# A change to a kernel

A Trainium2 kernel in raw Bass. Each change is traced through the code before it is run; then its result is given, and at the end why.

## The inputs

From the reference program:

~~~python
D_MODEL = 1024
BATCH = 1
SEQ = 128
DEPTH = 2
DEC_BATCH = 1
DEC_SEQ = 512
PAST_LEN = 128
GRID_W = 64
N_EVEN = (DEPTH + 1) // 2
N_ODD = DEPTH // 2
N_ATTN_LAYERS = N_EVEN
N_MOD = 6
EPS = 1e-6
CONV_WIDTH = 512
CONV_KERNEL = 31
N_HEADS = 8
N_KV_HEADS = 2
HEAD_DIM = 64
ATTN_WIDTH = N_HEADS * HEAD_DIM
KV_WIDTH = N_KV_HEADS * HEAD_DIM
Q_BLOCK = 128
ROPE_THETA = 10000.0
FOURIER_GROUPS = 4
FOURIER_GROUP_DIM = 128
FOURIER_WIDTH = FOURIER_GROUPS * FOURIER_GROUP_DIM
SHORT_WIDTH = 512
SHORT_KERNEL = 3
EVEN_IN = 2 * CONV_WIDTH + ATTN_WIDTH + 2 * KV_WIDTH
EVEN_OUT = CONV_WIDTH + ATTN_WIDTH
ODD_IN = FOURIER_WIDTH + 3 * SHORT_WIDTH
ODD_OUT = FOURIER_WIDTH + SHORT_WIDTH
PEER_HEADS = 8
PEER_KEYS = 128
PEER_EXPERTS = PEER_KEYS * PEER_KEYS
PEER_QDIM = 256
PEER_HALF = PEER_QDIM // 2
PEER_TOPK = 16
PEER_TOKEN_BLOCK = 128
kernel_name = 'hybrid_diffusion_prefix_trunk_step'
~~~

The reference program's inputs, by name, type and shape:

~~~text
x_prompt: float32 [1, 128, 1024]
x_sample: float32 [1, 512, 1024]
cache_k: float32 [1, 1, 128, 2, 64]
cache_v: float32 [1, 1, 128, 2, 64]
c: float32 [1, 1024]
c_ctx: float32 [1024]
w_mod: float32 [2, 1024, 6144]
b_mod: float32 [2, 6144]
norm_mix_g: float32 [2, 1024]
norm_ffn_g: float32 [2, 1024]
w_in_even: float32 [1, 1024, 1792]
w_out_even: float32 [1, 1024, 1024]
conv_dw_w: float32 [1, 31, 512]
conv_dw_b: float32 [1, 512]
conv_ln_g: float32 [1, 512]
conv_ln_b: float32 [1, 512]
q_norm_g: float32 [1, 64]
k_norm_g: float32 [1, 64]
w_in_odd: float32 [1, 1024, 2048]
w_out_odd: float32 [1, 1024, 1024]
short_conv_w: float32 [1, 3, 512]
peer_wq: float32 [2, 1024, 2048]
peer_keys: float32 [2, 8, 2, 128, 128]
peer_u: float32 [2, 16384, 1024]
peer_v: float32 [2, 16384, 1024]
final_norm_g: float32 [1024]
~~~

## The kernel

This version passes the check below. Parts that the changes do not touch are left out, as marked.

~~~python
from contextlib import ExitStack
import numpy as np
import concourse.bass as bass
from concourse import mybir
F32 = mybir.dt.float32
U32 = mybir.dt.uint32
ALU = mybir.AluOpType
ACT = mybir.ActivationFunctionType
AX = mybir.AxisListType.X
P = 128
D = 1024
DC = D // P
HEADS = 8
# ... lines 14 to 16 left out
EPS = 1e-6
NU = 8
NV = 8
NW = 3
# ... lines 21 to 26 stand in the diff
DIAG_AT = (10, 13, 0, 4)
GROUPS = TOPK // 4
NEG = -3.0e38
CONVK = 31
CW_ROWS = CONVK + 3
PAD = CONVK // 2
HD = 64
QK = 640
# ... lines 35 to 37 left out
BLOCKS = {CTX: [0], SMP: [1, 2, 3, 4]}
PARTS = {CTX: ((0, 1),), SMP: ((0, 1), (1, 4))}
MOD_SLICES = ((0, 8), (8, 24))
FIRST_ORDER = ([("wmod", s) for s in range(8)] + [("win", 0), ("win", 2), ("wmod", 8), ("win", 1), ("win", 3), ("wmod", 9),
               ("wmod", 10), ("win", 4), ("win", 5), ("win", 6)] + [("wmod", s) for s in range(11, 24)])
# ... lines 43 to 55 left out
ROWS = HEADS * TOPK
# ... lines 57 to 90 left out
        for q, (lo, hi) in enumerate(PARTS[g]):
# ... lines 92 to 120 left out
def plan_weights():
    order = []
    def mod(part):
# ... lines 124 to 137 left out
        for q, (lo, hi) in enumerate(PARTS[g]):
# ... lines 139 to 151 left out
    for n, entry in enumerate(order):
        key, last, dmas = entry
        slot = n % NWA if n < early else (n - early) % NW
# ... lines 155 to 158 left out
def build(nc, T, outs):
    boxes = plan_boxes()
    weights = plan_weights()
    y_prompt, y_sample, new_k, new_v = outs
    with ExitStack() as ctx:
        def sb(name, shape, dt=F32):
            return ctx.enter_context(nc.sbuf_tensor(name, shape, dt))
        def sem(name):
            return ctx.enter_context(nc.semaphore(name))
        def dram(name, shape):
            return nc.dram_tensor(name, shape, F32, kind="Internal").ap()
        modrow = dram("modrow", [2, 2, 6, D])
# ... lines 171 to 182 left out
        u_ring = sb("u_ring", [P, NU, D])
# ... lines 184 to 186 left out
        h_next, x_seg, g_seg, t_seg = (seg_bufs[:, n, :] for n in range(4))
# ... lines 188 to 214 left out
        CAT = sb("CAT", [P, 4096])
# ... lines 216 to 218 left out
        ps_v = ctx.enter_context(nc.psum_tensor("ps_v", [P, D], F32))
        ps_box = [ctx.enter_context(nc.psum_tensor(f"ps_box{i}", [P, BOX], F32)) for i in range(BOXES)]
        h_cur = ctx.enter_context(nc.psum_tensor("h_cur", [P, D], F32))
# ... lines 222 to 249 left out
        w_landed = [sem(f"w_landed{i}") for i in range(NWA)]
        named = {}
        def S(*key):
            name = "_".join(str(k) for k in key)
            if name not in named:
                named[name] = sem(name)
            return named[name]
        def wait(eng, s, n, use=""):
            if isinstance(n, int):
                if n > 0:
                    eng.wait_ge(s, n)
# ... lines 261 to 274 left out
        class Segments:
# ... lines 276 to 287 left out
            def wait(self, s, n, use):
# ... lines 289 to 293 left out
                self.eng.wait_ge(s, reg)
                self.eng.reg_add(reg, reg, 1)
                self.at[s, use][1] = n.base + 1
            def __exit__(self, *exc):
                for key, (reg, at) in self.at.items():
                    per_seg, first = self.counts[key]
# ... lines 300 to 302 left out
        class Chain:
            def __init__(self, eng, s):
                self.eng, self.s, self.n = eng, s, 0
            def __call__(self, ins):
                self.n += 1
                ins.then_inc(self.s, 1)
                self.eng.wait_ge(self.s, self.n)
            def restart(self):
                self.eng.sem_clear(self.s)
                self.n = 0
        def rate(l, g, name, at=None):
            found = RATES.get((l, g), {}).get(name, 0)
            return found[at] if isinstance(found, tuple) else found
        def stored(eng, l, g, q, h):
            lo, hi = PARTS[g][q]
            eng.wait_ge(S("stage_out", l, g, q, h % 2), 16 * (hi - lo) * (h // 2 + (0 if (l, g) == (0, CTX) else 1)))
        def index(n):
            return n if isinstance(n, int) else n.value()
        def fill(pe, key):
            box, use = boxes[key]
            if use:
                pe.wait_ge(box_free[box], use)
            return ps_box[box]
        def filled(ins, key):
            ins.then_inc(box_ready[boxes[key][0]], 1)
        def take(eng, key):
            box, use = boxes[key]
            eng.wait_ge(box_ready[box], use + 1)
            return ps_box[box]
        def give(ins, key):
            ins.then_inc(box_free[boxes[key][0]], 1)
        def given(eng, key):
            box, use = boxes[key]
            eng.wait_ge(box_free[box], use + 1)
        def slot_view(slot):
            if slot < NW:
                home = w_slots[:, slot, 0:DC * WC]
            elif slot < NW + 4:
                home = v_ring[:, 2 * (slot - NW):2 * (slot - NW) + 2, :].rearrange("p n d -> p (n d)")
            else:
                home = seg_bufs[:, 2 * (slot - NW - 4):2 * (slot - NW - 4) + 2, :].rearrange("p n d -> p (n d)")
            return home.rearrange("p (c n) -> p c n", c=DC)
        def weight(pe, key):
# ... lines 346 to 351 stand in the diff
            slot, _, before = weights[key]
            if before is not None and before[1] is None:
                sp.wait_ge(S("wmod_read", before[0][1]), before[0][2] + 1)
# ... lines 355 to 361 stand in the diff
            return P * len(BLOCKS[g])
        def ht(g):
            return HT[:, 0:8 * tokens(g)].rearrange("p (c t) -> p c t", c=8)
        def cat(b):
            return CAT[:, b * D:(b + 1) * D].rearrange("p (c t) -> p c t", c=8)
        def cat_row(c, lo, hi):
            return CAT[:, lo * D:hi * D].rearrange("p (b c t) -> p c b t", c=8, t=P)[:, c]
        def by_block(ap):
            return ap.rearrange("p (b t) -> p b t", t=P)
        def h2_t(g, q):
            lo, hi = PARTS[g][q]
            home = CAT if (g, q) == (SMP, 0) else HT
# ... lines 374 to 388 left out
        raw = CAT[:, 0:768]
        nrm = CAT[:, 768:768 + QK]
        rot = CAT[:, 1408:1408 + QK]
        kdup = CAT[:, 2048:2304]
        gain = CAT[:, 2304:2304 + QK]
# ... lines 394 to 439 left out
            else:
                home = AR[:, 1280 + 1024 * j:1280 + 1024 * j + (hi - lo) * 256]
            return home.rearrange("p (b j k) -> p b j k", b=hi - lo, j=2)
# ... lines 443 to 468 stand in the diff
            per_seg = {(h_ready, ""): (1, 1), (x_new, ""): (1, 0), (y_new, ""): (1, -5), (x_stored, ""): (16, 0)}
            sp.dma_start(ident[:], T["ident"]).then_inc(const_in, 16)
            def tables_load():
                for dst, src in ((iota16, "iota16"), (rope, "rope"), (dft_ch, "dft_ch")):
                    sp.dma_start(dst[:], T[src]).then_inc(tables_in, 16)
            def cond_in():
# ... lines 475 to 505 stand in the diff
            def mix_in(l, g):
                bc_in(l, g)
                x_in(l, g)
# ... lines 509 to 511 left out
            def x_in(l, g):
                for b in range(3 if (l, g) == (1, SMP) else len(BLOCKS[g])):
                    if l == 1:
                        src = xb[BLOCKS[g][b]]
                    else:
                        src = T["x_prompt" if g == CTX else "x_sample"][0, b * P:(b + 1) * P, :]
                    sp.dma_start(XM[:, b, :], src).then_inc(S("xm_in", l, g), 16)
                if (l, g) == (1, CTX):
                    sp.dma_start(cw_raw[0:3, :], T["short_conv_w"][0]).then_inc(S("cw_in", l, g), 16)
            def even_in(g):
                for s in (0, 2, 1, 3, 4, 5, 6):
                    load_weight(sp, ("win", 0, g, s), T["w_in_even"][0], s * WC)
                    if s == 3:
                        box, use = boxes[("hT", 0, g, 3)]
                        sp.wait_ge(box_ready[box], use + 1)
                        sp.dma_start(raw[:, 512:640], T["cache_k"][0, 0].rearrange("t v d -> t (v d)")).then_inc(S("cache_in"), 16)
                        sp.dma_start(v_t[:, 0, :], T["cache_v"][0, 0].rearrange("t v d -> t (v d)")).then_inc(S("cache_in"), 16)
# ... lines 529 to 532 left out
            def odd_in(g, beside=lambda: None):
# ... lines 534 to 539 left out
                sp.dma_start(dft_t(g), T["dft_ctx" if g == CTX else "dft_smp"]).then_inc(S("dft_in", g), 16)
# ... lines 541 to 576 left out
            def final_in():
                box, use = boxes[("q", 1, SMP, 0, 15)]
                sp.wait_ge(box_ready[box], use + 1)
                sp.dma_start(final_g, T["final_norm_g"].partition_broadcast(P)).then_inc(fg_landed, 16)
# ... lines 581 to 586 left out
            def load_seg(seg, l, g):
                sp.dma_start(x_seg[:, :], xa[index(seg)]).then_inc(seg_landed, 16)
                sp.dma_start(g_seg[:, :], modrow[l, g, 5].partition_broadcast(P)).then_inc(seg_landed, 16)
            def store_seg(seg, l):
# ... lines 591 to 593 left out
                else:
                    wait(sp, y_new, seg - 4)
                    dst = y_prompt[0] if isinstance(seg, int) and seg == 5 else y_sample[0].rearrange("(b p) d -> b p d", p=P)[index(seg - 6)]
                    sp.dma_start(dst, t_seg[:, :]).then_inc(x_stored, 16)
                wait(sp, x_stored, 16 * (seg + 1))
            def segment(seg, l, g, l_before):
                load_h(seg + 1)
                store_seg(seg - 1, l_before)
                load_seg(seg, l, g)
# ... lines 603 to 609 stand in the diff
                    x_in(0, CTX)
                elif (kind, s) == ("wmod", 7):
# ... lines 612 to 628 stand in the diff
            prep(0, CTX, 0)
            mix_in(0, SMP)
            prep_end(0, CTX, 0)
            later_in(0)
            even_in(SMP)
            later_weights(0)
            gate_in(0, SMP)
            wout_in(0, SMP, 0)
# ... lines 637 to 643 stand in the diff
            store_seg(0, 0)
            load_seg(1, 0, SMP)
            later_in(2)
            later_weights(2)
            wout_in(0, SMP, 1)
            later_out(2)
            out_end(0, SMP, 1)
            prep(0, SMP, 1)
            prep_end(0, SMP, 1)
# ... lines 653 to 659 stand in the diff
            out_in(1, CTX, 0)
            prep(1, CTX, 0)
            load_h(5)
            mix_in(1, SMP)
# ... lines 664 to 677 left out
        def _(pool):
            per_seg = {(dots_done, ""): (128, 1 - NU), (vsum_done, ""): (32, -7), (topk_done, ""): (8, 1),
                       (idx_v_done, ""): (8, 0)}
            u_rows = T["peer_u"].rearrange("l e d -> (l e) d")
            v_rows = T["peer_v"].rearrange("l e d -> (l e) d")
            def gather_u(i, h, k):
                wait(pool, dots_done, 16 * i + k - NU + 1)
                pool.indirect_dma_start(out=u_ring[:, k % NU, :], out_offset=None, in_=u_rows,
# ... lines 686 to 733 left out
        def _(pe):
# ... lines 735 to 743 left out
            def rows(n):
                for _ in range(n):
# ... lines 746 to 755 left out
                    if isinstance(seg, int) and seg == 9 and r >= ROWS - TOPK:
                        last_step(r)
                        if r < ROWS - NV:
                            ring = u_ring
# ... lines 760 to 763 left out
                    for half in range(2):
                        for q in range(4):
                            last = nc.tensor.matmul(ps_v[QUARTER * q:QUARTER * q + QUARTER, 512 * half:512 * half + 512],
                                                    w_diag[:, c % GROUPS, q, :],
                                                    ring[:, (r - 3 + q) % NV, 512 * half:512 * half + 512],
# ... lines 769 to 781 left out
                    rows(ROWS - place[1])
                    start(1)
            def cond():
                pe.wait_ge(S("cond_in"), 32)
# ... lines 786 to 815 stand in the diff
            def cw_turn(l, g):
                rows = CW_ROWS if l == 0 else 3
                pe.wait_ge(S("cw_in", l, g), 16 * (4 if l == 0 else 1))
                box = fill(pe, ("cwT", l, g))
                for c in range(4):
                    last = nc.tensor.transpose(box[:, c * rows:(c + 1) * rows], cw_raw[0:rows, c * P:(c + 1) * P],
                                               ident[0:rows, 0:rows])
                filled(last, ("cwT", l, g))
            def turn_h(l, g, name, ready, q=None, part=None):
                for b in range(*(part or ((0, len(BLOCKS[g])) if q is None else PARTS[g][q]))):
                    pe.wait_ge(S(ready, l, g), b + 1)
                    box = fill(pe, (name, l, g, b))
                    src = h_tile(b) if name == "hT" else h2_tile(l, g, b)
                    for c in range(DC):
                        last = nc.tensor.transpose(box[:, c * P:(c + 1) * P], src[:, c * P:(c + 1) * P], ident[:, :])
                    filled(last, (name, l, g, b))
                    rows(rate(l, g, "norm") if q is None else rate(l, g, "norm2", q))
            def proj_t(out, w, col, h):
                for c in range(DC):
                    last = nc.tensor.matmul(out, w[:, c, col:col + P], h[:, c, :], start=(c == 0), stop=(c == DC - 1))
                return last
            def even_a(g, beside=lambda c: None):
                t, nb = tokens(g), len(BLOCKS[g])
                h = ht(g)
                given(pe, ("hT", 0, g, nb - 1))
                for c in range(4):
                    wv = weight(pe, ("win", 0, g, c // 2))
                    wg = weight(pe, ("win", 0, g, 2 + c // 2))
                    box = fill(pe, ("vg", g, c))
                    proj_t(box[:, 512:512 + t], wg, (c % 2) * P, h)
                    filled(proj_t(box[:, 0:t], wv, (c % 2) * P, h), ("vg", g, c))
# ... lines 847 to 926 left out
            def odd_a(g):
# ... lines 928 to 930 left out
                for name, c in ODD_STEPS:
                    box = fill(pe, (name, g, c))
                    first = {"fT": 0, "cv": 4, "gb": 2}[name]
# ... lines 934 to 1072 left out
        def _(act):
# ... lines 1074 to 1085 left out
            def spread_weights(i):
                wait(act, w_done, i + 1, "spread")
                wait(act, diag_done, GROUPS * i, "spread")
                for e in range(4):
                    for q in range(4):
                        dst, src = by_quarter(w_v[:, :], w_tok[:, :], e, q)
                        last = nc.scalar.activation(dst, src, ACT.Copy)
                last.then_inc(w_v_done, 1)
            def spread_indices(i, h):
                wait(act, topk_done, i + 1, "spread")
                wait(act, vsum_done, GROUPS * (i - 1), "spread")
                for e in range(4):
                    for q in range(4):
                        dst, src = by_quarter(idx_v[:, h % 2, :], idx[:, h % 2, :], e, q)
# ... lines 1100 to 1110 left out
            def take_h(seg):
                wait(act, dots_done, 128 * seg, "h")
                wait(act, h_landed, 16 * seg + 16)
                nc.scalar.activation(h_cur[:, :], h_next[:, :], ACT.Copy).then_inc(h_ready, 1)
            def seg_square(seg):
                wait(act, x_new, seg + 1)
                chain(nc.scalar.activation(t_seg[:, :], x_seg[:, :], ACT.Square, accum_out=seg_st[:, 0:1]))
                nc.scalar.activation(seg_st[:, 1:2], seg_st[:, 0:1], ACT.Sqrt, bias=eps[:, 0:1], scale=1.0 / D).then_inc(ss_done, 1)
# ... lines 1119 to 1161 left out
            def small_in():
                act.dma_start(cw_raw[0:CONVK, :], T["conv_dw_w"][0]).then_inc(S("cw_in", 0, CTX), 16)
                for j, name in enumerate(("conv_dw_b", "conv_ln_g", "conv_ln_b")):
                    act.dma_start(cw_raw[CONVK + j:CONVK + j + 1, :], T[name]).then_inc(S("cw_in", 0, CTX), 16)
                for h in range(10):
                    act.dma_start(gain[:, HD * h:HD * (h + 1)],
                                  T["q_norm_g" if h < 8 else "k_norm_g"][0].partition_broadcast(P)).then_inc(S("gain_in", CTX), 16)
            def cw_sb(l, g):
                rows = CW_ROWS if l == 0 else 3
                box = take(act, ("cwT", l, g))
                dst = cw if l == 0 else cw_odd
                act.wait_ge(S("xm_in", l, g), 16 * len(BLOCKS[g]))
                give(nc.scalar.activation(dst, box[:, 0:4 * rows].rearrange("p (c r) -> p c r", c=4), ACT.Copy), ("cwT", l, g))
            def keep_last():
                act.wait_ge(x_new, 5)
                nc.scalar.activation(XM[:, 3, :], x_seg[:, :], ACT.Copy).then_inc(S("x_kept"), 1)
            def norm(l, g, name, q=None, part=None):
# ... lines 1179 to 1187 left out
                for b in range(lo, hi):
# ... lines 1189 to 1191 left out
                    junk = h_tile(b) if q is None else CAT[:, b * D:(b + 1) * D]
                    chain(nc.scalar.activation(junk, XM[:, b, :], ACT.Square, accum_out=st[:, at + b:at + b + 1]))
                    nc.scalar.activation(st[:, at + 4 + b:at + 5 + b], st[:, at + b:at + b + 1], ACT.Sqrt, bias=eps[:, 0:1],
                                         scale=1.0 / D).then_inc(S("rms", name, l, g), 1)
                    if b > lo:
                        h_sb(l, g, name, b - 1, q)
                        rows(n)
                h_sb(l, g, name, hi - 1, q)
                rows(n)
            def h_sb(l, g, name, b, q):
                if (l, g, name) == (0, CTX, "hT"):
                    both = take(act, ("modT",)).rearrange("p (j n) -> p j n", j=2)[:, :, 0:16]
                    give(nc.scalar.activation(mod_t.rearrange("p (j n) -> p j n", j=2), both, ACT.Copy), ("modT",))
                    given(act, ("modT",))
                box = take(act, (name, l, g, b))
                if (l, g, name) == (0, CTX, "hT"):
                    for c in range(DC):
                        at = 16 * (c % 2) + 2 * (c // 2)
                        last = nc.scalar.activation(ht(g)[:, c, :], box[:, c * P:(c + 1) * P], ACT.Identity,
                                                    scale=mod_t[:, at + 8:at + 9], bias=mod_t[:, at:at + 1])
                    give(last, (name, l, g, b))
                    return
                dst, at = (ht(g), b * P) if q is None else (h2_t(g, q), (b - PARTS[g][q][0]) * P)
                give(nc.scalar.activation(dst[:, :, at:at + P], box[:, :].rearrange("p (c t) -> p c t", c=8), ACT.Copy),
                     (name, l, g, b))
            def even_a(g):
                t = tokens(g)
                for c in range(4):
                    box = take(act, ("vg", g, c))
                    if c >= 2:
                        given(act, ("vg", g, c - 2))
# ... lines 1223 to 1225 left out
            def even_qkv(g):
                off = 1 if g == SMP else 0
                if g == SMP:
                    box = take(act, ("ckT", g))
                    give(nc.scalar.activation(k_t(g)[:, :, 0:P], box[:, 0:256].rearrange("p (v t) -> p v t", v=2), ACT.Copy,
                                              scale=HD ** -0.5), ("ckT", g))
                for b in range(len(BLOCKS[g])):
                    box = take(act, ("qkv", g, b))
# ... lines 1234 to 1237 left out
                    nc.scalar.activation(raw[:, 0:QK], box[:, 0:QK], ACT.Copy)
                    give(nc.scalar.activation(v_t[:, b + off, :], box[:, QK:QK + P], ACT.Copy), ("qkv", g, b))
                    rows(rate(0, g, "qkv"))
                    act.wait_ge(S("qk_ss", g), b + 1)
                    nc.scalar.activation(st[:, 34:44], st[:, 24:34], ACT.Sqrt, bias=eps[:, 0:1], scale=1.0 / HD).then_inc(S("qk_rms", g), 1)
                    box = take(act, ("qkT", g, b))
                    nc.scalar.activation(q_t(g)[:, :, b * P:(b + 1) * P], box[:, 0:512].rearrange("p (c t) -> p c t", c=4), ACT.Copy)
                    give(nc.scalar.activation(k_t(g)[:, :, (b + off) * P:(b + off + 1) * P],
                                              box[:, 512:768].rearrange("p (v t) -> p v t", v=2), ACT.Copy,
                                              scale=HD ** -0.5), ("qkT", g, b))
# ... lines 1248 to 1279 left out
            def conv_norm(g, q):
# ... lines 1281 to 1290 left out
                for c in range(4):
                    nc.scalar.activation(cat_row(c, lo, hi), by_block(out[:, c, :]), ACT.Silu, scale=cw[:, c, CONVK + 1:CONVK + 2],
                                         bias=cw[:, c, CONVK + 2:CONVK + 3]).then_inc(S("cat_a", g), 1)
            def odd_a(g):
                t = tokens(g)
                for name, c in ODD_STEPS:
# ... lines 1297 to 1299 left out
                    elif name == "cv":
# ... lines 1301 to 1303 left out
                        nc.scalar.activation(gc_sb[:, 0:t], box[:, 0:t], ACT.Copy).then_inc(S("gc", g), 1)
# ... lines 1305 to 1439 left out
        def _(dve):
# ... lines 1441 to 1450 left out
            def dot(seg, r):
# ... lines 1452 to 1455 left out
                nc.vector.tensor_tensor_reduce(u_ring[:, k % NU, :], u_ring[:, k % NU, :], h_cur[:, :], 1.0, 0.0,
                                               ALU.mult, ALU.add, act_v[:, h % 2, k:k + 1]).then_inc(dots_done, 1)
            def diagonal(i, c):
# ... lines 1459 to 1462 left out
                nc.vector.tensor_tensor(w_diag[:, c, :, :], w_v[:, 4 * c:4 * c + 4].unsqueeze(2).to_broadcast([P, 4, QUARTER]),
                                        eye4[:, :].unsqueeze(1).to_broadcast([P, 4, QUARTER]), ALU.mult).then_inc(diag_done, 1)
# ... lines 1465 to 1470 left out
            def topk(seg, h):
# ... lines 1472 to 1477 left out
                chain(nc.vector.tensor_tensor(cand[:, :, :], sv[:, 0, :].unsqueeze(2).to_broadcast([P, 16, 16]),
                                              sv[:, 1, :].unsqueeze(1).to_broadcast([P, 16, 16]), ALU.add))
                flat = cand[:, :, :].rearrange("p a b -> p (a b)")
                top16(fv[:, h % 2, :], fi[:, :], flat, cand_rep)
                nc.vector.tensor_scalar(neg_max[:, h % 2:h % 2 + 1], fv[:, h % 2, 0:1], -1.0, None, ALU.mult).then_inc(negmax_done, 1)
# ... lines 1483 to 1486 left out
                for j in range(2):
                    last = nc.vector.tensor_tensor(onehot[:, j], abf[:, j, :].unsqueeze(2).to_broadcast([P, 16, 16]),
                                                   iota16[:, :].unsqueeze(1).to_broadcast([P, 16, 16]), ALU.is_equal)
                chain(last)
                for j in range(2):
                    last = nc.vector.tensor_tensor(onehot[:, j], onehot[:, j],
                                                   sif[:, j, :].unsqueeze(1).to_broadcast([P, 16, 16]), ALU.mult)
                chain(last)
                chain(nc.vector.tensor_reduce(e01[:, :, :], onehot[:, :, :, :], AX, ALU.add))
                chain(nc.vector.scalar_tensor_tensor(e01[:, 0, :], e01[:, 0, :], float(KEYS), e01[:, 1, :], ALU.mult, ALU.add))
                wait(dve, idx_v_done, i - 1, "idx")
                nc.vector.tensor_scalar(idx[:, h % 2, :], e01[:, 0, :], float(l * EXPERTS), None, ALU.add).then_inc(topk_done, 1)
            def weigh(i, h):
# ... lines 1500 to 1503 left out
                nc.vector.scalar_tensor_tensor(w_tok[:, :], gelu_v[:, h % 2, :], ex_rec[:, h % 4:h % 4 + 1], ex[:, h % 4, :],
                                               ALU.mult, ALU.mult).then_inc(w_done, 1)
            def seg_end(seg, l):
# ... lines 1507 to 1513 stand in the diff
                if l == 1:
                    dve.wait_ge(fg_landed, 16)
                    wait(dve, ss_done, seg - 4)
                    chain(nc.vector.reciprocal(seg_st[:, 2:3], seg_st[:, 1:2]))
                    nc.vector.scalar_tensor_tensor(t_seg[:, :], x_seg[:, :], seg_st[:, 2:3], final_g, ALU.mult,
                                                   ALU.mult).then_inc(y_new, 1)
# ... lines 1520 to 1542 left out
                    rows(rate(1, g, "f_end"))
                elif (name, c) == ("gb", 1):
                    rows(rate(1, g, "cv_end"))
            def next_segment(h):
# ... lines 1547 to 1584 stand in the diff
                nc.vector.tensor_scalar(h_tile(0), XM[:, 0, :], st[:, 8:9], None, ALU.mult).then_inc(S("h_tok", 0, CTX), 1)
            def norm(l, g, name, q=None, part=None):
                lo, hi = part or ((0, len(BLOCKS[g])) if q is None else PARTS[g][q])
                at = 0 if name == "hT" else 12
# ... lines 1589 to 1594 left out
                for b in range(lo, hi):
# ... lines 1596 to 1599 left out
                    chain(nc.vector.scalar_tensor_tensor(dst, XM[:, b, :], r, BC[:, 0, :], ALU.mult, ALU.mult))
                    nc.vector.tensor_tensor(dst, dst, BC[:, 1, :], ALU.add).then_inc(S("h_tok" if name == "hT" else "h2_tok", l, g), 1)
                    rows(rate(l, g, "norm") if q is None else rate(l, g, "norm2", q))
            def even_a(g, beside=lambda c: None):
# ... lines 1604 to 1607 left out
                for c in range(4):
                    dve.wait_ge(S("sig", g), c + 1)
                    box = take(dve, ("vg", g, c))
                    give(nc.vector.tensor_tensor(u[:, c, PAD:PAD + t], box[:, 0:t], small(c)[:, 0:t], ALU.mult), ("vg", g, c))
# ... lines 1612 to 1621 left out
            def even_qkv(g):
# ... lines 1623 to 1629 left out
                for b in range(len(BLOCKS[g])):
                    given(dve, ("qkv", g, b))
                    chain(nc.vector.tensor_tensor(nrm, raw[:, 0:QK], raw[:, 0:QK], ALU.mult))
                    nc.vector.tensor_reduce(st[:, 24:34], heads(nrm), AX, ALU.add).then_inc(S("qk_ss", g), 1)
# ... lines 1634 to 1653 left out
            def conv(g, q, lo, hi):
                first, end = (P * b for b in PARTS[g][q])
# ... lines 1656 to 1663 left out
                for j in range(lo, hi):
                    for c in range(4):
                        src = u[:, c, first + j:end + j]
                        if j == 0:
                            ins = nc.vector.tensor_scalar(out[:, c, :], src, cw[:, c, 0:1], cw[:, c, CONVK:CONVK + 1],
                                                          ALU.mult, ALU.add)
                        else:
                            dve.wait_ge(S("conv", g), done + 4 * j + c - 3)
                            ins = nc.vector.scalar_tensor_tensor(out[:, c, :], src, cw[:, c, j:j + 1], out[:, c, :],
                                                                 ALU.mult, ALU.add)
                        ins.then_inc(S("conv", g), 1)
            def attend(g, b, q, taps, beside=lambda h: None, later=lambda h: None, cut=lambda h: None):
# ... lines 1676 to 1698 left out
                nc.vector.tensor_tensor(o, o, o_sum(b).unsqueeze(2).to_broadcast([P, HEADS, HD]), ALU.mult).then_inc(S("o_unit", g), 1)
            def conv_norm(g, q):
# ... lines 1701 to 1709 left out
                nc.vector.tensor_tensor(out, out, small(0)[:, 0:t].unsqueeze(1).to_broadcast([P, 4, t]), ALU.mult).then_inc(S("conv_unit", g), 1)
# ... lines 1711 to 1737 left out
            def mix_out(l, g, q):
# ... lines 1739 to 1741 left out
                for s in range(4):
                    for b in range(lo, hi):
# ... lines 1744 to 1748 left out
                        last = nc.vector.tensor_tensor(x, x, tmp, ALU.add)
# ... lines 1750 to 1827 left out
_INS = ["x_prompt", "x_sample", "cache_k", "cache_v", "c", "c_ctx", "w_mod", "b_mod", "norm_mix_g", "norm_ffn_g",
# ... lines 1829 to 1831 left out
def shape_tables():
# ... lines 1833 to 1840 left out
    grid_w, half, theta = 64, HD // 2, 10000.0
# ... lines 1842 to 1846 left out
    for part, n, scale in ((0, 2, 1), (1, 4, 2)):
# ... lines 1848 to 1851 left out
def kernel(**inputs):
# ... lines 1853 to 1858 left out
    given = {name: _np.ascontiguousarray(inputs[name]) for name in _INS}
# ... lines 1860 to 1867 left out
~~~

## The check

Each version is built for the chip and then run in the instruction-level simulator with its race detector on. The run must end, and the outputs must be finite and agree with the reference within bounds. A version can fail by a data race, a semaphore race, a deadlock, NaN or inf, wrong values, a read of memory that it has not written, or a refusal by the build. The simulator fills memory that was never written with NaN and refuses most reads of bytes that still belong to an earlier tile.

## Change 1, to the kernel above

~~~diff
--- before.py
+++ after.py
@@ -21,6 +21,7 @@
 NWA = 9
 WC = 256
 QUARTER = P // 4
+MC = D // 4
 V_LAG = 8
 LATE = 4
 WEIGH = 6
@@ -346,6 +347,10 @@
             slot, count, _ = weights[key]
             pe.wait_ge(w_landed[slot], count)
             return slot_view(slot)
+        def mod_view(slot):
+            return slot_view(slot).rearrange("p c n -> p (c n)").rearrange("p (c n) -> p c n", c=2)
+        def mod_src(l, s):
+            return T["w_mod"][l].rearrange("(a c p) n -> a p c n", a=4, p=P)[s % 4][:, :, s // 4 * D:s // 4 * D + D]
         def weight_keys(key):
             return w_slots[:, weights[key][0], DC * WC:DC * WC + 2 * P].rearrange("p (j d) -> p j d", j=2)
         def load_weight(sp, key, src, col, extra=None):
@@ -355,7 +360,10 @@
             elif before is not None:
                 box, use = boxes[before[1]]
                 sp.wait_ge(box_ready[box], use + 1)
-            sp.dma_start(slot_view(slot), src.rearrange("(c p) n -> p c n", p=P)[:, :, col:col + WC]).then_inc(w_landed[slot], 16)
+            if key[0] == "wmod":
+                sp.dma_start(mod_view(slot), mod_src(key[1], key[2])).then_inc(w_landed[slot], 16)
+            else:
+                sp.dma_start(slot_view(slot), src.rearrange("(c p) n -> p c n", p=P)[:, :, col:col + WC]).then_inc(w_landed[slot], 16)
             if extra is not None:
                 sp.dma_start(weight_keys(key), extra).then_inc(w_landed[slot], 16)
         def tokens(g):
@@ -443,26 +451,25 @@
         final_g = CAT[:, 0:D]
         cond_raw = AR[0:16, 16:16 + P]
         def mod_at(part, what):
-            n = P * (MOD_SLICES[part][1] - MOD_SLICES[part][0])
+            n = MC * (MOD_SLICES[part][1] - MOD_SLICES[part][0]) // 4
             at = 16 + 2560 * part + {"row": 0, "bias": n, "gain": 2 * n}[what]
-            return u_ring[:, :, :].rearrange("p n d -> p (n d)")[:, at:at + (4 * P if what == "gain" else n)]
-        later_gain = CAT[:, 3584:4096]
+            return u_ring[:, :, :].rearrange("p n d -> p (n d)")[:, at:at + (MC if what == "gain" else n)]
+        later_gain = CAT[:, 3584:3584 + MC]
         def is_scale(s):
             return s // 4 in (1, 4)
         mod_t = u_ring[:, 7, 100:132]
-        def mod_bank(s):
-            box = (ps_v, h_cur)[s // 2 % 2]
-            return box[:, 512 * (s % 2):512 * (s % 2) + P]
+        def mod_bank(m):
+            box = (ps_v, h_cur)[m // 2 % 2]
+            return box[:, 512 * (m % 2):512 * (m % 2) + MC]
         def mod_rows_in(eng):
             for part in range(2):
                 lo, hi = MOD_SLICES[part]
-                bias = T["b_mod"][0, lo * WC:hi * WC].rearrange("(k j n) -> j k n", j=2, n=P)
-                gain = T["norm_ffn_g" if part else "norm_mix_g"][0].rearrange("(k j n) -> j k n", j=2, n=P)
-                for j in range(2):
-                    eng.dma_start(mod_at(part, "bias")[32 * j:32 * j + 2, :].rearrange("g (k n) -> g k n", n=P),
+                bias = T["b_mod"][0, lo * WC:hi * WC].rearrange("(m j n) -> j m n", j=4, n=MC)
+                gain = T["norm_ffn_g" if part else "norm_mix_g"][0].rearrange("(j n) -> j n", j=4)
+                for j in range(4):
+                    eng.dma_start(mod_at(part, "bias")[32 * j:32 * j + 2, :].rearrange("g (m n) -> g m n", n=MC),
                                   bias[j].partition_broadcast(2)).then_inc(S("mod_in", part), 16)
-                    eng.dma_start(mod_at(part, "gain")[32 * j:32 * j + 2, :].rearrange("g (k n) -> g k n", n=P),
-                                  gain[j].partition_broadcast(2)).then_inc(S("mod_in", part), 16)
+                    eng.dma_start(mod_at(part, "gain")[32 * j:32 * j + 2, :], gain[j].partition_broadcast(2)).then_inc(S("mod_in", part), 16)
         block = ctx.enter_context(nc.Block())
         @block.sync
         def _(sp):
@@ -475,31 +482,30 @@
                 sp.dma_start(cond_raw[0:8, :], T["c_ctx"].rearrange("(k p) -> k p", p=P)).then_inc(S("cond_in"), 16)
                 sp.dma_start(cond_raw[8:16, :], T["c"][0].rearrange("(k p) -> k p", p=P)).then_inc(S("cond_in"), 16)
             def row_home(l, m, j, row, at, n):
-                sp.dma_start(modrow[l, :, m:m + n].rearrange("g m (k j n) -> j g (m k) n", j=2, n=P)[j],
-                             row[32 * j:32 * j + 2, at:at + 4 * P * n].rearrange("g (k n) -> g k n", n=P)
+                sp.dma_start(modrow[l, :, m:m + n].rearrange("g m (j n) -> j g m n", j=4)[j],
+                             row[32 * j:32 * j + 2, at:at + MC * n].rearrange("g (m n) -> g m n", n=MC)
                              ).then_inc(S("mod_out", l), 16)
             def rows_out(part, first, end):
-                for j in range(2):
-                    row_home(0, first, j, mod_at(part, "row"), P * 4 * (first - MOD_SLICES[part][0] // 4), end - first)
+                for j in range(4):
+                    row_home(0, first, j, mod_at(part, "row"), MC * (first - MOD_SLICES[part][0] // 4), end - first)
             def later_in(part):
                 at = HEADS * WC * part
-                bias = T["b_mod"][1, at:at + HEADS * WC].rearrange("(k j n) -> j k n", j=2, n=P)
-                for j in range(2):
-                    sp.dma_start(t_seg[32 * j:32 * j + 2, :].rearrange("g (k n) -> g k n", n=P),
+                bias = T["b_mod"][1, at:at + HEADS * WC].rearrange("(m j n) -> j m n", j=4, n=MC)
+                for j in range(4):
+                    sp.dma_start(t_seg[32 * j:32 * j + 2, 0:2 * MC].rearrange("g (m n) -> g m n", n=MC),
                                  bias[j].partition_broadcast(2)).then_inc(S("later_in"), 16)
                 if part != 1:
-                    gain = T["norm_ffn_g" if part else "norm_mix_g"][1].rearrange("(k j n) -> j k n", j=2, n=P)
-                    for j in range(2):
-                        sp.dma_start(later_gain[32 * j:32 * j + 2, :].rearrange("g (k n) -> g k n", n=P),
-                                     gain[j].partition_broadcast(2)).then_inc(S("later_in"), 16)
+                    gain = T["norm_ffn_g" if part else "norm_mix_g"][1].rearrange("(j n) -> j n", j=4)
+                    for j in range(4):
+                        sp.dma_start(later_gain[32 * j:32 * j + 2, :], gain[j].partition_broadcast(2)).then_inc(S("later_in"), 16)
             def later_weights(part):
                 for s in range(HEADS * part, HEADS * part + HEADS):
-                    load_weight(sp, ("wmod", 1, s), T["w_mod"][1], s * WC)
+                    load_weight(sp, ("wmod", 1, s), None, 0)
             def later_out(part):
                 given(sp, ("mod", HEADS * part + HEADS - 1))
                 if part != 1:
-                    sp.wait_ge(S("later_row"), 4 if part == 0 else 8)
-                for j in range(2):
+                    sp.wait_ge(S("later_row"), 1 if part == 0 else 2)
+                for j in range(4):
                     row_home(1, 2 * part, j, t_seg, 0, 2)
             def load_bc(l, g, m, slot, name):
                 sp.dma_start(BC[:, slot, :], modrow[l, g, m].partition_broadcast(P)).then_inc(S(name, l, g), 16)
@@ -603,7 +609,7 @@
             cond_in()
             for n, (kind, s) in enumerate(FIRST_ORDER):
                 if kind == "wmod":
-                    load_weight(sp, ("wmod", 0, s), T["w_mod"][0], s * WC)
+                    load_weight(sp, ("wmod", 0, s), None, 0)
                 else:
                     load_weight(sp, ("win", 0, CTX, s), T["w_in_even"][0], s * WC)
                 if (kind, s) == ("wmod", 2):
@@ -612,17 +618,17 @@
                     tables_load()
                 elif (kind, s) == ("wmod", 20):
                     kv_out()
-                    sp.wait_ge(S("mod_taken"), 12)
+                    sp.wait_ge(S("mod_taken"), 3)
                     rows_out(1, 2, 3)
-            sp.wait_ge(S("mod_out", 0), 32)
+            sp.wait_ge(S("mod_out", 0), 64)
             load_bc(0, CTX, 2, 2, "bc_gate")
             wout_in(0, CTX, 0)
-            sp.wait_ge(S("mod_taken"), 24)
-            sp.wait_ge(S("mod_row"), 8)
+            sp.wait_ge(S("mod_taken"), 6)
+            sp.wait_ge(S("mod_row"), 2)
             rows_out(1, 3, 6)
             rows_out(0, 0, 2)
             sp.wait_ge(S("kv_out"), 32)
-            sp.wait_ge(S("mod_out", 0), 96)
+            sp.wait_ge(S("mod_out", 0), 192)
             load_bc(0, CTX, 4, 0, "bc_ffn")
             load_bc(0, CTX, 3, 1, "bc_ffn")
             out_end(0, CTX, 0)
@@ -637,7 +643,7 @@
             later_out(0)
             out_end(0, SMP, 0)
             prep(0, SMP, 0)
-            sp.wait_ge(S("mod_out", 1), 32)
+            sp.wait_ge(S("mod_out", 1), 64)
             later_in(1)
             later_weights(1)
             later_out(1)
@@ -653,7 +659,7 @@
             store_seg(1, 0)
             load_seg(2, 0, SMP)
             load_h(3)
-            sp.wait_ge(S("mod_out", 1), 96)
+            sp.wait_ge(S("mod_out", 1), 192)
             segment(3, 0, SMP, 0)
             mix_in(1, CTX)
             odd_in(CTX, lambda: (store_seg(3, 0), load_seg(4, 0, SMP)))
@@ -786,30 +792,31 @@
                 box = fill(pe, ("condT",))
                 filled(nc.tensor.transpose(box[:, 0:16], cond_raw, ident[0:16, 0:16]), ("condT",))
                 given(pe, ("condT",))
-            def mod_product(out, l, s):
-                w = weight(pe, ("wmod", l, s))
+            def mod_product(out, l, s, start, stop):
+                weight(pe, ("wmod", l, s))
+                w = mod_view(weights[("wmod", l, s)][0])
                 ct = cond_t.rearrange("p (g c) -> p c g", g=2)
-                for c in range(DC):
-                    for j in range(2):
-                        last = nc.tensor.matmul(out[32 * j:32 * j + 2, :], ct[:, c, :], w[:, c, j * P:(j + 1) * P],
-                                                start=(c == 0), stop=(c == DC - 1))
+                for c in range(2):
+                    for j in range(4):
+                        last = nc.tensor.matmul(out[32 * j:32 * j + 2, :], ct[:, 2 * (s % 4) + c, :], w[:, c, j * MC:(j + 1) * MC],
+                                                start=(start and c == 0), stop=(stop and c == 1))
                 return last
             def slices(which):
                 for s in which:
-                    if s >= 4:
-                        pe.wait_ge(S("mod_taken"), s - 3)
-                    mod_product(mod_bank(s), 0, s).then_inc(S("wmod_read", 0), 1)
+                    if s % 4 == 0 and s >= 16:
+                        pe.wait_ge(S("mod_taken"), s // 4 - 3)
+                    mod_product(mod_bank(s // 4), 0, s, s % 4 == 0, s % 4 == 3).then_inc(S("wmod_read", 0), 1)
             def later_slice(s):
-                filled(mod_product(fill(pe, ("mod", s))[:, 0:P], 1, s), ("mod", s))
+                filled(mod_product(fill(pe, ("mod", s))[:, 0:MC], 1, s, True, True), ("mod", s))
             def mod_turn():
-                pe.wait_ge(S("mod_taken"), 8)
-                pe.wait_ge(S("mod_row"), 4)
+                pe.wait_ge(S("mod_taken"), 2)
+                pe.wait_ge(S("mod_row"), 1)
                 box = fill(pe, ("modT",))
                 for m in range(2):
                     for c in range(DC):
-                        s, j = 4 * m + c // 2, c % 2
-                        row = mod_at(0, "row")[32 * j:32 * j + 2, P * s:P * s + P]
-                        at = 512 * j + 8 * m + 2 * (c // 2)
+                        j, half = c // 2, c % 2
+                        row = mod_at(0, "row")[32 * j:32 * j + 2, MC * m + P * half:MC * m + P * half + P]
+                        at = 512 * half + 8 * m + 2 * j
                         last = nc.tensor.transpose(box[:, at:at + 2], row,
                                                    ident[32 * j:32 * j + 2, 32 * j:32 * j + 2])
                 filled(last, ("modT",))
@@ -1507,7 +1514,7 @@
                 wait(dve, vsum_done, 32 * seg + 32, "end")
                 wait(dve, seg_landed, 32 * seg + 32)
                 if isinstance(seg, int) and seg == 0:
-                    dve.wait_ge(S("mod_out", 1), 64)
+                    dve.wait_ge(S("mod_out", 1), 128)
                 nc.vector.tensor_tensor(t_seg[:, :], ps_v[:, :], g_seg[:, :], ALU.mult).then_inc(acc_free, 1)
                 wait(dve, acc_free, seg + 1)
                 nc.vector.tensor_tensor(x_seg[:, :], x_seg[:, :], t_seg[:, :], ALU.add).then_inc(x_new, 1)
@@ -1547,38 +1554,38 @@
                 if h == LAST_HEAD:
                     rows(ROWS - place[1])
                     start(1)
-            def mod_slice(part, s):
-                dve.wait_ge(S("mod_in", part), 16 * 4)
-                dve.wait_ge(S("wmod_read", 0), s + 1)
-                at = P * (s - MOD_SLICES[part][0])
-                src = mod_bank(s)
-                for j in range(2):
-                    row = mod_at(part, "row")[32 * j:32 * j + 2, at:at + P]
-                    ins = nc.vector.tensor_tensor(row, src[32 * j:32 * j + 2, :], mod_at(part, "bias")[32 * j:32 * j + 2, at:at + P], ALU.add)
+            def mod_vector(part, m):
+                dve.wait_ge(S("mod_in", part), 16 * 8)
+                dve.wait_ge(S("wmod_read", 0), 4 * m + 4)
+                at = MC * (m - MOD_SLICES[part][0] // 4)
+                src = mod_bank(m)
+                for j in range(4):
+                    row = mod_at(part, "row")[32 * j:32 * j + 2, at:at + MC]
+                    ins = nc.vector.tensor_tensor(row, src[32 * j:32 * j + 2, :], mod_at(part, "bias")[32 * j:32 * j + 2, at:at + MC], ALU.add)
                 ins.then_inc(S("mod_taken"), 1)
-                if is_scale(s):
-                    dve.wait_ge(S("mod_taken"), s + 1)
-                    scaled(mod_at(part, "row"), at, mod_at(part, "gain"), s).then_inc(S("mod_row"), 1)
-            def scaled(rows, at, gains, s):
-                for j in range(2):
-                    row = rows[32 * j:32 * j + 2, at:at + P]
-                    gain = gains[32 * j:32 * j + 2, P * (s % 4):P * (s % 4) + P]
-                    ins = nc.vector.scalar_tensor_tensor(row, row, 1.0, gain, ALU.add, ALU.mult)
+                if is_scale(4 * m):
+                    dve.wait_ge(S("mod_taken"), m + 1)
+                    scaled(mod_at(part, "row"), at, mod_at(part, "gain")).then_inc(S("mod_row"), 1)
+            def scaled(rows, at, gains):
+                for j in range(4):
+                    row = rows[32 * j:32 * j + 2, at:at + MC]
+                    ins = nc.vector.scalar_tensor_tensor(row, row, 1.0, gains[32 * j:32 * j + 2, :], ALU.add, ALU.mult)
                 return ins
             def slices(which):
                 for s in which:
-                    mod_slice(int(s >= MOD_SLICES[1][0]), s)
+                    if s % 4 == 3:
+                        mod_vector(int(s >= MOD_SLICES[1][0]), s // 4)
             def later_slice(s):
-                part, at = s // HEADS, P * (s % HEADS)
-                dve.wait_ge(S("later_in"), 16 * (4, 6, 10)[part])
+                part, at = s // HEADS, MC * (s % HEADS // 4)
+                dve.wait_ge(S("later_in"), 16 * (8, 12, 20)[part])
                 box = take(dve, ("mod", s))
-                for j in range(2):
-                    row = t_seg[32 * j:32 * j + 2, at:at + P]
-                    ins = nc.vector.tensor_tensor(row, box[32 * j:32 * j + 2, 0:P], row, ALU.add)
-                give(ins, ("mod", s))
-                if is_scale(s):
+                if s % 4:
+                    given(dve, ("mod", s - 1))
+                row = t_seg[0:98, at:at + MC]
+                give(nc.vector.tensor_tensor(row, box[0:98, 0:MC], row, ALU.add), ("mod", s))
+                if is_scale(s) and s % 4 == 3:
                     given(dve, ("mod", s))
-                    scaled(t_seg, at, later_gain, s).then_inc(S("later_row"), 1)
+                    scaled(t_seg, at, later_gain).then_inc(S("later_row"), 1)
             def unit_rows():
                 dve.wait_ge(S("rms", "hT", 0, CTX), 1)
                 chain(nc.vector.reciprocal(st[:, 8:9], st[:, 4:5]))
~~~

### Trace

1. Hunks in order.
- `MC = D // 4` = 256.
- `mod_view`, `mod_src`: a wmod slot becomes [128, 2, 1024], two contraction chunks by one whole modulation vector.
- `load_weight`: wmod branch, same `w_landed[slot]`.
- `mod_at`, `later_gain`, `mod_bank`, `mod_rows_in`: `u_ring` columns, `CAT` 3584:3840, 256-column outputs in `ps_v`/`h_cur` banks, rows now at partitions 0, 32, 64, 96; `mod_in` +8 DMAs per part.
- `row_home`, `rows_out`, `later_in`, `later_out`: four DMAs instead of two; `mod_out`, `later_in`, `later_row`.
- sp waits on `mod_taken`, `mod_row`, `mod_out` rescaled.
- PE `mod_product`, `slices`, `later_slice`, `mod_turn`: accumulation over four slices; transposes from four partition bases.
- `seg_end`: 64 becomes 128.
- DVE `mod_vector`, `scaled`, `slices`, `later_slice`: per-vector work, and a 98-partition add.

2. Does the weight layout match the contraction? `mod_src(l, s)` takes rows 256·(s%4) + 128c + p and columns 1024·(s//4) onward. PE uses `ct[:, 2 * (s % 4) + c, :]`. s=0 gives chunks 0, 1; s=6 gives 4, 5 of vector 1; s=23 gives 6, 7 of vector 5. Each slot still holds 2048 elements per partition. The match is exact.

3. Is accumulation over four slices sound? `start=(start and c == 0)` is true only at s%4=0, c=0, once for each of four quadrants. The Trainium skill's PSUM page makes the cleared region bank × written quadrants, so the four j groups do not clear each other. K is 128 throughout, so these are column tiles. `mod_bank`: m=0..3 take ps_v bank 0, ps_v bank 1, h_cur bank 0, h_cur bank 1; m=4 returns to ps_v bank 0. PE waits `mod_taken` ≥ 1 at s=16 and ≥ 2 at s=20, which closes the reuse.

4. Layer 0 counts. `mod_in` per part: 4 × 2 = 8 DMAs, wait 16·8. `wmod_read` wait is 4m+4: 4, 12, 24 for m=0, 2, 5. `mod_taken` totals 6, `mod_row` totals 2 (m=1, 4). sp's wait for 3 at load 20 needs only s ≤ 11, already loaded. `mod_out` 0: 64 after `rows_out(1, 2, 3)`, then 192. No deadlock appears here.

5. `u_ring` extents. Part 0: row 16:528, bias 528:1040, gain 1040:1296. Part 1: 2576:3600, 3600:4624, 4624:4880. These lie inside the old column range, short of `mod_t` at 7268. Bias and gain rows 32j:32j+2 are written by DMA before `mod_vector` reads them.

6. Layer 1 counts. `later_in`: 8, then 12, then 20 DMAs; DVE waits 16·(8, 12, 20). `later_row` increments at s=7 and s=19, matching 1 and 2. `mod_out` 1: 64, 128, 192, and `seg_end(0)` waits 128, covering parts 0 and 1 before it overwrites `t_seg`. How `seg_end(1)` is ordered after part 2's output rests partly on lines left out.

7. Is the 98-partition add safe? `row = t_seg[0:98, at:at + MC]` takes in rows 2..31, 34..63, 66..95, which no bias DMA writes. `t_seg` is `seg_bufs` 3, half of weight slot 8, which early weights fill on all 128 partitions if the hidden `early` exceeds 8. The PSUM junk rows were covered by earlier full-height users such as the hT transposes, which write all 1024 columns. Junk stays in junk rows: `row_home` sends only 32j:32j+2. For s=1, `given(dve, ("mod", 0))` orders the read after the previous in-place add; s=4 changes columns. The sum over s=0..3 plus bias is right. A read of unwritten bytes looks unlikely, although the box plan is not printed.

8. `mod_turn`, the remaining place. Before, the row tile was j = c%2 and the output column `512 * j + ...`: partitions 0 wrote bank 0 and partitions 32 wrote bank 1. Now `j, half = c // 2, c % 2` and `at = 512 * half + 8 * m + 2 * j`. By hand for m=0:
- c=0: input partitions 0:2, box column 0, bank 0.
- c=1: partitions 0:2, column 512, bank 1.
- c=2: partitions 32:34, column 2, bank 0.
- c=4: partitions 64:66, column 4, bank 0.
- c=7: partitions 96:98, column 518, bank 1.
The addresses suit the readers: `at = 16 * (c % 2) + 2 * (c // 2)` in `h_sb` finds the same columns. The values would therefore be right.

9. Can those transposes collide? Each has K=2 at base 32j, so it occupies row tile 32j, and each writes all 128 output partitions, so every quadrant of the bank. c=0 and c=2 are different row tiles writing bank 0; only c=1 stands between them, in tile 0 and bank 1. No semaphore separates them; only `filled(last, ...)` signals at the end. The PSUM page says different row tiles may not access one bank at once, that software must synchronise them, and that narrow outputs of 1–2 columns give silent errors. TensorE's in-order start does not order them, since different row groups run concurrently. The old placement gave each row tile its own bank, although 32 columns fit in one; that separation is what the change loses. Nothing printed closes this.

10. Other legality: row and column bases 64 and 96 are permitted tile positions, and `ident[96:98, 96:98]` is a true identity block. In `scaled`, both SBUF inputs start in the same quadrant. These close.

11. Weighing: counts, layouts and accumulation agree. The 98-partition add is a lesser risk of reading unwritten data. The fault first met is in `mod_turn`, early in layer 0: four row tiles write into shared PSUM banks without ordering. The forecast is a PSUM bank conflict reported as a race; the remaining doubt is whether the detector models row tiles on one engine.

Verdict before the run: it fails with a data race (chance of passing: 27 in 100).

### Result

The version failed with a data race.

~~~text
PsumBankConflict: PSUM bank conflict (core 0): PE WRITE(ps_box0) and the earlier PE WRITE(ps_box0) both use PSUM bank 2, partitions 0-31, and nothing orders them: the earlier instruction is PE instruction #74 and engine PE is only synchronized with PE instructions through #73. PSUM collision: two Tensor Engine matmuls from different row tiles (stationary operands at SBUF partitions 0 and 32, tiling mode 32x128) write the same PSUM bank quadrant (partitions 0-127 and 0-127) without ordering. The PE array runs different row tiles of one tiling mode concurrently; on trn2 this is NRT error 1004 (PSUM_COLLISION) at 4 or more fp32 columns per matmul and silently wrong sums at 1-2 columns.
Prior Instruction I-8659 :  PE Matmult wait:S[box_free0]>=1 out=[dt.float32@ps_box0_set:[[1024, 128], [1, 2]]] in=[dt.float32@ident_set:[[128, 2], [1, 2]], dt.float32@u_ring_set+16:[[8192, 2], [1, 128]]] start_tensor_calc=True stop_tensor_calc=True is_transpose=True tile_size=(32, 128) tile_position=(0, 0) 
Current Instruction I-8661 :  PE Matmult out=[dt.float32@ps_box0_set+2:[[1024, 128], [1, 2]]] in=[dt.float32@ident_set+4128:[[128, 2], [1, 2]], dt.float32@u_ring_set+262160:[[8192, 2], [1, 128]]] start_tensor_calc=True stop_tensor_calc=True is_transpose=True tile_size=(32, 128) tile_position=(32, 0) 
~~~

## Trying a fix

Step 9 found this fault. The message's I-8659 at `tile_position=(0, 0)` and I-8661 at (32, 0) are `mod_turn`'s c=0 and c=2, both writing `ps_box0`, bank 2. A repair must complete each row tile's transposes before the next tile starts; two banks cannot separate four tiles.

~~~diff
--- before.py
+++ after.py
@@ -813,11 +813,13 @@
                 pe.wait_ge(S("mod_row"), 1)
                 box = fill(pe, ("modT",))
-                for m in range(2):
-                    for c in range(DC):
-                        j, half = c // 2, c % 2
+                for j in range(4):
+                    for m, half in ((0, 0), (0, 1), (1, 0), (1, 1)):
                         row = mod_at(0, "row")[32 * j:32 * j + 2, MC * m + P * half:MC * m + P * half + P]
                         at = 512 * half + 8 * m + 2 * j
                         last = nc.tensor.transpose(box[:, at:at + 2], row,
                                                    ident[32 * j:32 * j + 2, 32 * j:32 * j + 2])
+                    if j < 3:
+                        last.then_inc(S("mod_turned"), 1)
+                        pe.wait_ge(S("mod_turned"), j + 1)
                 filled(last, ("modT",))
             def cw_turn(l, g):
~~~

The transposes now run one row tile at a time, and PE waits for completion at each of the three changes of tile, so no two tiles overlap in either bank. Addresses and the final `filled` stay the same. One semaphore is added, and the total in use is not printed. The greater risk is a fault hidden so far, above all the 98-partition add in `later_slice` reading unwritten or unordered bytes of `t_seg` or its box. Chance of passing: 77 in 100.

The patched version passed the check.

The run confirms that waiting between row tiles removes the conflict and that the loop over `j` keeps the values right; the patched version was not run on a chip. The patch cures the fault: each tile's transposes finish before the next tile's begin. It gives up the overlap of different row tiles inside `mod_turn` and adds one semaphore, while the change's four-row layout stays whole. The second fault that the forecast feared did not show in the check. The try's "A repair must complete each row tile's transposes before the next tile starts" is too strong: separate banks for the four row tiles, with the readers changed to match, would also satisfy the rule. Ordering is what the two banks of this box call for.

## Why change 1 failed

The deciding rule is on the Trainium skill's PSUM page and in the message: TensorE writes from different row tiles of one tiling mode may not reach one bank and quadrant at once, and software must order them.

Before the change, `j = c % 2` with `512 * j` gave each of the two row tiles its own bank, so they needed no order.

A chip could be harmed: page and message both give silently wrong sums at these 2-column outputs. That harm was not run.

The trace in hindsight. Step 9 decided it, on the columns worked out in step 8. Step 1's "`mod_in` +8 DMAs per part" is false: the change adds four, from 4 to 8, as step 4's total shows.

Step 6's order for `seg_end(1)`, and step 7's value for `early` and its cover for PSUM junk rows, rested on left-out lines or a guess. The result settles step 11's doubt: the detector does model row tiles. The 98-partition add of step 7 stands unchanged in the patched version, which passed, so the check finds no fault in it; how it behaves on a chip was not run.

To carry over. When a change spreads the operands of small matmuls or transposes over more start partitions, list the row tile, the tiling mode, the PSUM bank and the output quadrants of each unordered TensorE write: different row tiles of one tiling mode that write the same quadrant need separate banks, or an ordering, even where the columns are disjoint.
